# A change to a kernel

A Trainium2 kernel in raw Bass. Each change is traced through the code before it is run; then its result is given, and at the end why.

## The inputs

From the reference program:

~~~python
D_MODEL = 1024
BATCH = 1
SEQ = 1024
DEPTH = 1
DEC_BATCH = 8
DEC_SEQ = 1
PAST_LEN = 8192
PAGE_SIZE = 128
H_RET = 8
DK_RET = 64
DV_RET = 64
RET_WIDTH = H_RET * DV_RET
RET_CHUNK = 128
RET_ROPE_BASE = 10000.0
H_ATT = 8
HD_ATT = 64
ATT_WIDTH = H_ATT * HD_ATT
ATT_ROPE_THETA = 500000.0
ROT_DIMS = HD_ATT // 4
DILATIONS = ((128, 1), (512, 4), (2048, 16))
WINDOW_MAX = 2048
Q_BLOCK = 128
MIX_WIDTH = RET_WIDTH + ATT_WIDTH
PROJ_WIDTH = 4 * RET_WIDTH + 3 * ATT_WIDTH
PROJ_SPLITS = (RET_WIDTH, 2 * RET_WIDTH, 3 * RET_WIDTH, 4 * RET_WIDTH,
               4 * RET_WIDTH + ATT_WIDTH, 4 * RET_WIDTH + 2 * ATT_WIDTH)
D_FF = 2816
CONV_W = 3
PLE_DIM = 256
LN_EPS = 1e-5
ALPHA = (2 * DEPTH) ** 0.25
BETA = (8 * DEPTH) ** -0.25
kernel_name = "hymba_retnet_dilated_convffn_step"
_drawn_inputs = setup_inputs
def setup_inputs(seed: int = 0) -> dict:
    key = jax.random.key(seed)
    ks = jax.random.split(key, 22)
    f32 = jnp.float32
    win_buf = min(WINDOW_MAX, PAST_LEN)
    two_f = 2 * D_FF
    def nrm(k, shape, scale):
        return jax.random.normal(k, shape, f32) * scale
    return {
        'x_prompt': nrm(ks[0], (BATCH, SEQ, D_MODEL), 1.0),
        'x_sample': nrm(ks[1], (DEC_BATCH, DEC_SEQ, D_MODEL), 1.0),
        'cache_k_win': nrm(ks[2], (DEPTH, DEC_BATCH, win_buf, H_ATT, HD_ATT), 1.0),
        'cache_v_win': nrm(ks[3], (DEPTH, DEC_BATCH, win_buf, H_ATT, HD_ATT), 1.0),
        'state_ret': nrm(ks[4], (DEPTH, DEC_BATCH, H_RET, DK_RET, DV_RET), 0.5),
        'state_conv': nrm(ks[5], (DEPTH, DEC_BATCH, CONV_W - 1, two_f), 1.0),
        'p_prompt': nrm(ks[6], (DEPTH, BATCH, SEQ, PLE_DIM), 1.0),
        'p_sample': nrm(ks[7], (DEPTH, DEC_BATCH, DEC_SEQ, PLE_DIM), 1.0),
        'ln_in_g': 1.0 + nrm(ks[8], (D_MODEL,), 0.02),
        'ln_in_b': nrm(ks[9], (D_MODEL,), 0.02),
        'w_in': nrm(ks[10], (DEPTH, D_MODEL, PROJ_WIDTH), D_MODEL ** -0.5),
        'w_out': nrm(ks[11], (DEPTH, MIX_WIDTH, D_MODEL), BETA * MIX_WIDTH ** -0.5),
        'ln1_g': 1.0 + nrm(ks[12], (DEPTH, D_MODEL), 0.02),
        'ln1_b': nrm(ks[13], (DEPTH, D_MODEL), 0.02),
        'w_up': nrm(ks[14], (DEPTH, D_MODEL, two_f), D_MODEL ** -0.5),
        'conv_w': nrm(ks[15], (DEPTH, CONV_W, two_f), CONV_W ** -0.5),
        'conv_b': nrm(ks[16], (DEPTH, two_f), 0.02),
        'w_down': nrm(ks[17], (DEPTH, D_FF, D_MODEL), BETA * D_FF ** -0.5),
        'w_ple_gate': nrm(ks[18], (DEPTH, D_MODEL, D_MODEL), D_MODEL ** -0.5),
        'w_ple_proj': nrm(ks[19], (DEPTH, PLE_DIM, D_MODEL), BETA * PLE_DIM ** -0.5),
        'ln2_g': 1.0 + nrm(ks[20], (DEPTH, D_MODEL), 0.02),
        'ln2_b': nrm(ks[21], (DEPTH, D_MODEL), 0.02),
    }
def setup_inputs(seed=0):
    import zlib
    import numpy as np
    out = dict(_drawn_inputs(seed))
    spreads = {}
    factors = {'ln1_g': 2.824, 'ln1_b': 2.692, 'conv_b': 6.469, 'ln2_g': 2.943, 'ln2_b': 2.748}
    for name, (base, spread) in spreads.items():
        noise = np.random.default_rng([zlib.crc32(name.encode()), seed]).standard_normal(out[name].shape)
        drawn = base * np.exp(spread * noise) if base else spread * noise
        out[name] = __import__('jax').numpy.asarray(drawn.astype(out[name].dtype))
    for name, factor in factors.items():
        out[name] = (out[name] * factor).astype(out[name].dtype)
    return out
~~~

## The kernel

This version passes the check below. Parts that the changes do not touch are left out, as marked.

~~~python
from contextlib import ExitStack
import numpy as np
import concourse.bass as bass
from concourse import mybir
F32 = mybir.dt.float32
F16 = mybir.dt.float16
ALU = mybir.AluOpType
ACT = mybir.ActivationFunctionType
AX_X = mybir.AxisListType.X
ds = bass.ds
P = 128
D = 1024
SEQ = 1024
NB = 8
NT = SEQ // P
KD = D // P
H = 8
E = 64
HP = H // 2
# ... lines 20 to 24 left out
PLE = 256
EPS = 1e-5
ALPHA = 2.0 ** 0.25
S_ACT = 16.0
S_W = 64.0
UNSCALE = 1.0 / (S_ACT * S_W)
ATT_SCALE = E ** -0.5
NEG = -1e30
BASE = 4
PASSES = ((0, 0), (0, 1), (1, 0))
def build(nc, x_prompt, x_sample, cache_k, cache_v, state_ret, state_conv, p_prompt, p_sample,
# ... lines 36 to 40 left out
    with outer:
        stage = ["all"]
        def sb(stack, name, shape, dt=F32):
            return stack.enter_context(nc.sbuf_tensor(f"{stage[0]}_{name}", shape, dt))
        own, before = [], []
# ... lines 46 to 78 left out
        CW = sb(outer, "CW", [P, 4, 2 * NCH])
# ... lines 80 to 82 left out
        WS = sb(outer, "WS", [P, 2, 2, KD, 512], F16)
# ... lines 84 to 95 left out
        with ExitStack() as st:
# ... lines 97 to 113 left out
            with nc.Block() as block:
                @block.sync
                def _(sp):
# ... lines 117 to 121 left out
                    def load_w(c):
                        sp.wait_ge(w_free, BASE + c + 1)
                        for k in range(2):
                            sp.dma_start(STG[:, c % 2, k].rearrange("p (j n) -> p j n", j=4),
                                         w_in_v[:, 2 * c + k, 0:4, 0, :]).then_inc(w_in_s[c % 2], 16)
# ... lines 127 to 149 left out
                def _(dve):
                    nc.vector.memset(EPSC[:], -0.5).then_inc(stats_seen, 1)
                    def stats(t, u, n, sem, count):
# ... lines 153 to 159 left out
                        nc.vector.tensor_scalar(VE[:n, u:u + 1], MV[:n, u, 1:2], EPS, None, ALU.add).then_inc(var_ready, 1)
# ... lines 161 to 167 left out
                    def low(t, n, b):
                        dve.wait_ge(hi_ready, BASE + t + 1)
                        nc.vector.scalar_tensor_tensor(
                            HT[:, 1, :, ds(t * P, n)], PS[:, b:b + 2].rearrange("p b (k n) -> p (b k) n", k=4)[:, :, :n],
                            S_ACT, HT[:, 0, :, ds(t * P, n)], ALU.mult, ALU.subtract).then_inc(lo_ready, 1)
                    def split(c):
                        dve.wait_ge(whi, BASE + c + 1)
                        nc.vector.scalar_tensor_tensor(WS[:, 0, 1, 2 * c:2 * c + 2], STG[:, c % 2], S_W,
                                                       WS[:, 0, 0, 2 * c:2 * c + 2], ALU.mult, ALU.subtract).then_inc(w_free, 1)
# ... lines 177 to 202 left out
                def _(pool):
# ... lines 204 to 206 left out
                    def scale(t, u, n):
                        pool.wait_ge(var_ready, BASE + t + 1)
                        nc.gpsimd.tensor_tensor(RSTD[:n, u:u + 1], VE[:n, u:u + 1], EPSC[:n, 0:1], ALU.pow).then_inc(rstd_ready, 1)
                    def shift(t, u, n):
# ... lines 211 to 213 left out
                        nc.gpsimd.tensor_tensor(HS[:n, u], XN[:n, u], LNP[:n, 1], ALU.add).then_inc(h_ready, 1)
# ... lines 215 to 248 left out
                def _(act):
                    def high(t, u, n):
                        act.wait_ge(h_ready, BASE + t + 1)
                        nc.scalar.activation(HRES[:n, t], HS[:n, u], ACT.Copy).then_inc(h_copied, 1)
                        act.wait_ge(turned, BASE + t + 1)
                        nc.scalar.activation(HT[:, 0, :, ds(t * P, n)],
                                             PS[:, 2 * u:2 * u + 2].rearrange("p b (k n) -> p (b k) n", k=4)[:, :, :n],
                                             ACT.Copy, scale=S_ACT).then_inc(hi_ready, 1)
                    def split(c):
                        act.wait_ge(w_in_s[c % 2], BASE + 32 * (c // 2) + 32)
                        nc.scalar.activation(WS[:, 0, 0, 2 * c:2 * c + 2], STG[:, c % 2], ACT.Copy,
                                             scale=S_W).then_inc(whi, 1)
# ... lines 261 to 277 left out
        with ExitStack() as st:
# ... lines 279 to 327 left out
            with nc.Block() as block:
                @block.sync
                def _(sp):
# ... lines 331 to 346 left out
                    sp.wait_ge(state_ready, BASE + HP * NT)
# ... lines 348 to 350 left out
                    sp.wait_ge(zs_out, BASE + 16 * HP + 32)
                    clear_before(sp)
                @block.tensor
                def _(pe):
                    def body(pe, p, kind):
                        slot = p % 2
                        for s in range(nsteps(kind)):
                            if kind != "after":
# ... lines 359 to 367 left out
                                for k in range(KD):
                                    for a, b in PASSES:
                                        mm = nc.tensor.matmul(Z(s)[:n], HT[:, a, k, s * P:s * P + n],
                                                              WS[:, slot, b, k, :], start=(k == 0 and (a, b) == (0, 0)),
# ... lines 372 to 374 left out
                            if t is not None:
# ... lines 376 to 381 left out
                            if t is not None:
# ... lines 383 to 388 left out
                                mm.then_inc(scored, 1)
                            q, t = tile_at(s, 3, p, kind)
                            if t is not None:
# ... lines 392 to 404 left out
                            if t is not None:
# ... lines 406 to 410 left out
                def _(act):
                    def body(act, p, kind):
                        cols = 384 if kind == "last" else 512
                        for s in range(nsteps(kind)):
                            if kind != "after":
                                act.wait_ge(halves, BASE + 18 * p + 2 * s + 2)
                                if s < NT:
# ... lines 418 to 420 left out
                                    nc.scalar.activation(V[:, s], Z(s)[:, 256:384], ACT.Copy, scale=UNSCALE)
                                    nc.scalar.activation(G[:, s], Z(s)[:, 384:512], ACT.Silu, scale=UNSCALE).then_inc(v_ready, 1)
                                else:
                                    act.wait_ge(zs_out, BASE + 16 * p)
                                    nc.scalar.activation(ZS[:NB, 256:384], Z(s)[:NB, 256:384], ACT.Copy, scale=UNSCALE)
                                    nc.scalar.activation(ZS[:NB, 384:512], Z(s)[:NB, 384:512], ACT.Silu,
                                                         scale=UNSCALE).then_inc(v_ready, 1)
                            q, t = tile_at(s, 1, p, kind)
                            if t is not None:
                                act.wait_ge(z_turned, BASE + 8 * q + t + 1)
                                act.wait_ge(scored, BASE + 8 * q + t - 1)
# ... lines 432 to 434 left out
                            if t is not None:
                                act.wait_ge(r_turned, BASE + 8 * q + t + 1)
                                nc.scalar.activation(MT[:, 0, q, t * P:(t + 1) * P], RB, ACT.Copy, scale=S_ACT).then_inc(rhi, 1)
                            if s in (1, 3, 5, 7) and kind != "after":
# ... lines 439 to 442 left out
                                nc.scalar.activation(WS[:, (p + 1) % 2, 0, 2 * c:2 * c + 2, 0:cols], STG[:, c % 2, :, 0:cols],
                                                     ACT.Copy, scale=S_W).then_inc(whi, 1)
                    staggered(body)(act)
                @block.vector
                def _(dve):
                    nc.vector.memset(STATE[:], 0.0).then_inc(state_zero, 1)
                    dve.wait_ge(state_zero, BASE + 1)
                    def turn_pairs(p, s, n, out):
# ... lines 451 to 459 left out
                        nc.vector.tensor_tensor(o[:, :, 0], c[:, :, 0], d[:, :, 1], ALU.subtract).then_inc(rotated, 1)
                        nc.vector.tensor_tensor(o[:, :, 1], c[:, :, 1], d[:, :, 0], ALU.add).then_inc(rotated, 1)
                    def body(dve, p, kind):
                        cols = 384 if kind == "last" else 512
                        for s in range(nsteps(kind)):
# ... lines 465 to 473 left out
                            if t is not None:
# ... lines 475 to 481 left out
                            if t is not None:
                                dve.wait_ge(scored, BASE + 8 * q + t + 1)
# ... lines 484 to 487 left out
                            if t is not None:
                                dve.wait_ge(out_ready, BASE + 8 * q + t + 1)
                                for h in range(2):
                                    r = slice(h * E, (h + 1) * E)
                                    mm = nc.vector.scalar_tensor_tensor(STATE[r, q, h * E:(h + 1) * E], STATE[r, q, h * E:(h + 1) * E],
                                                                        GCH[r, q:q + 1] if isinstance(q, int) else GCH[r, ds(q, 1)],
                                                                        UB[r, h * E:(h + 1) * E], ALU.mult, ALU.add)
# ... lines 495 to 502 left out
                                nc.vector.tensor_scalar(VE[:], MV[:, :, 1], EPS, None, ALU.add).then_inc(var_ready, 1)
                            qu, u = tile_at(s, 4, p, kind)
                            if u is not None:
                                dve.wait_ge(rhi, BASE + 8 * qu + u + 1)
                                nc.vector.scalar_tensor_tensor(MT[:, 1, qu, u * P:(u + 1) * P], RB, S_ACT,
                                                               MT[:, 0, qu, u * P:(u + 1) * P], ALU.mult, ALU.subtract).then_inc(rlo, 1)
                            if s in (1, 3, 5, 7) and kind != "after":
                                c = s // 2
                                dve.wait_ge(whi, BASE + 4 * p + c + 1)
                                nc.vector.scalar_tensor_tensor(WS[:, (p + 1) % 2, 1, 2 * c:2 * c + 2, 0:cols], STG[:, c % 2, :, 0:cols],
                                                               S_W, WS[:, (p + 1) % 2, 0, 2 * c:2 * c + 2, 0:cols],
                                                               ALU.mult, ALU.subtract).then_inc(w_free, 1)
                            if t is not None:
                                dve.wait_ge(rstd_ready, BASE + 8 * q + t + 1)
                                for h in range(2):
                                    nc.vector.tensor_scalar(RN[:, h * E:(h + 1) * E], OB[:, h * E:(h + 1) * E], MV[:, h, 0:1],
                                                            RSTD[:, h:h + 1], ALU.subtract, ALU.mult).then_inc(normed, 1)
# ... lines 520 to 524 left out
                def _(pool):
                    count_from_base(pool)
                    with pool.Fori(0, HP * NT) as n:
                        pool.wait_ge(var_ready, BASE + n + 1)
                        nc.gpsimd.tensor_tensor(RSTD[:], VE[:], EPSC[:], ALU.pow).then_inc(rstd_ready, 1)
        tables.close()
        end_stage()
        stage[0] = "attention"
# ... lines 533 to 539 stand in the diff
            T1 = sb(st, "T1", [P, 64])
            T2 = sb(st, "T2", [P, 64])
# ... lines 542 to 550 stand in the diff
            SUM = sb(st, "SUM", [P, 4])
            RCP = sb(st, "RCP", [P, 4])
            Z, OB = PS[:, 0:2], PS[:, 6:8]
            def S(h):
                return PS[:, 2 + 2 * h:4 + 2 * h].rearrange("p b n -> p (b n)")
# ... lines 556 to 561 stand in the diff
             p_hi, p_lo, o_ready, mhi, mlo, w_free, whi, scaled) = sems(
                "tab_in z_ready copied halves rotated qk_hi qk_lo v_hi v_lo scored masked neg_ready exp_ready rcp_ready "
                    "p_hi p_lo o_ready mhi mlo w_free whi scaled")
            w_in_s = sems("w_in_s0 w_in_s1")
            out_st = sems("out_st0 out_st1 out_st2 out_st3")
            qk_turned = sems("qk_turned0 qk_turned1")
            p_turned = sems("p_turned0 p_turned1 p_turned2 p_turned3")
            def split_of(g):
# ... lines 570 to 575 stand in the diff
                    return WS[:, c // 4, :, 2 * (c % 4):2 * (c % 4) + 2], STG[:, c % 2]
                return WS[:, (p + 1) % 2, :, 2 * c:2 * c + 2, 0:384], STG[:, c % 2, :, 0:384]
            with nc.Block() as block:
                @block.sync
                def _(sp):
                    sp.sem_inc(w_free, 2)
                    for dst, src in ((ROPE, c_rope_att), (MASK, c_mask)):
                        sp.dma_start(dst[:], src).then_inc(tab_in, 16)
                    def load_w(p, c):
                        sp.wait_ge(w_free, BASE + 4 * p + c + 1)
                        if p == HP - 1:
                            sp.dma_start(STG[:, c % 2], w_out[0, c * P:(c + 1) * P].rearrange("p (c n) -> p c n", c=2)).then_inc(w_in_s[c % 2], 16)
                            return
                        for k in range(2):
                            sp.dma_start(STG[:, c % 2, k, 0:384].rearrange("p (j n) -> p j n", j=3),
                                         w_in_v[:, 2 * c + k, 4:7, p + 1, :]).then_inc(w_in_s[c % 2], 16)
                    def turn_qk(g):
                        i, p, q = tile_of(g)
                        if i is not None:
                            sp.wait_ge(qk_lo, BASE + i + 1)
                            sp.wait_ge(qk_turned[i % 2], BASE + 16 * (i // 2))
                            if p >= 2:
                                sp.wait_ge(scored, BASE + NT * (p - 1))
                            sp.dma_start_transpose(QKT[:, p % 2, q], QK16[:, i % 2].rearrange("p a n -> p (a n)")).then_inc(qk_turned[i % 2], 16)
                    def store(g):
                        if not 0 <= g < NG:
# ... lines 602 to 604 left out
                        for j, pr, sm in ((1, kwin_p, kwin_s), (2, vwin_p, vwin_s)):
                            cols = slice(j * P, (j + 1) * P)
                            if s < NT:
                                sp.dma_start(pr.rearrange("a b (t p) h e -> p (a b t) (h e)", p=P)[:, s, p * P:(p + 1) * P],
                                             QKV[:, g % 4, cols]).then_inc(out_st[g % 4], 16)
                            else:
                                sp.dma_start(sm.rearrange("a b t h e -> (a b t) (h e)")[:, p * P:(p + 1) * P],
                                             QKV[:NB, g % 4, cols]).then_inc(out_st[g % 4], 16)
                        if s == NT:
# ... lines 614 to 641 stand in the diff
                @block.gpsimd
                def _(pool):
                    count_from_base(pool)
                    for g in range(NG):
                        i, p, q = tile_of(g)
                        if i is None:
                            continue
                        pool.wait_ge(rotated, BASE + 2 * g + 2)
                        if i >= 2:
                            pool.wait_ge(qk_turned[i % 2], BASE + 16 * (i // 2))
                        nc.gpsimd.tensor_scalar(QK16[:, i % 2, 0], QKV[:, g % 4, 0:256], 1.0, None, ALU.mult).then_inc(qk_hi, 1)
                        pool.wait_ge(qk_hi, BASE + i + 1)
# ... lines 654 to 662 stand in the diff
                        p, s = divmod(g, NT + 1)
                        n = P if s < NT else NB
                        if s == 0:
                            pe.wait_ge(w_free, BASE + 4 * p + 2)
                        if g >= 2:
                            pe.wait_ge(copied, BASE + g - 1)
                        for k in range(KD):
                            for a, b in PASSES:
                                mm = nc.tensor.matmul(Z[:n, g % 2, 0:384], HT[:, a, k, s * P:s * P + n],
                                                      WS[:, p % 2, b, k, 0:384], start=(k == 0 and (a, b) == (0, 0)),
                                                      stop=(k == KD - 1 and (a, b) == (1, 0)))
                        mm.then_inc(z_ready, 1)
                    def score(g):
                        i, p, q = tile_of(g)
                        if i is None:
# ... lines 678 to 681 left out
                        pe.wait_ge(masked, BASE + 2 * i)
# ... lines 683 to 690 left out
                        mm.then_inc(scored, 1)
                    def values(g):
                        i, p, q = tile_of(g)
                        if i is None:
                            return
                        for h in range(2):
                            x = 2 * i + h
                            pe.wait_ge(p_turned[x % 4], BASE + 16 * (x // 4 + 1))
                        pe.wait_ge(v_lo, BASE + i + 1)
                        if q % 4 == 0 and i >= 8:
                            pe.wait_ge(mlo, BASE + i // 4 - 1)
                        for kb in range(q + 1):
# ... lines 703 to 709 stand in the diff
                    for g in range(NG + LP):
                        if g < NG:
                            project(g)
                        score(g - LS)
# ... lines 714 to 742 stand in the diff
                                act.wait_ge(w_in_s[c % 2], BASE + 64 * p + 32 * (c // 2) + 32)
# ... lines 744 to 749 stand in the diff
                        if g >= NG:
                            return
                        s = g % (NT + 1)
                        n = P if s < NT else NB
                        act.wait_ge(z_ready, BASE + g + 1)
                        if g >= 4:
                            act.wait_ge(out_st[g % 4], BASE + stored(g))
                            act.wait_ge(v_lo, BASE + g - 3 - (g - 4) // (NT + 1) - (1 if (g - 4) % (NT + 1) == NT else 0))
                        nc.scalar.activation(QKV[:n, g % 4], Z[:n, g % 2, 0:384], ACT.Copy, scale=UNSCALE).then_inc(copied, 1)
                    def out(g):
                        i, p, q = tile_of(g)
                        if i is not None and q % 4 == 3:
# ... lines 762 to 808 stand in the diff
                            dst, src = weights(p, c)
                            nc.vector.scalar_tensor_tensor(dst[:, 1], src, S_W, dst[:, 0], ALU.mult, ALU.subtract).then_inc(w_free, 1)
                    def rotate(g):
                        if g >= NG:
                            return
                        s = g % (NT + 1)
                        n = P if s < NT else NB
                        dve.wait_ge(copied, BASE + g + 1)
                        dve.wait_ge(rotated, BASE + 2 * g)
                        o = QKV[:n, g % 4, 0:256].rearrange("p (g e) -> p g e", g=4)
# ... lines 819 to 823 left out
                        dve.wait_ge(halves, BASE + 2 * g + 2)
                        nc.vector.tensor_tensor(o[:, :, 0:8], c[:, :, 0], d[:, :, 1], ALU.subtract).then_inc(rotated, 1)
                        nc.vector.tensor_tensor(o[:, :, 8:16], c[:, :, 1], d[:, :, 0], ALU.add).then_inc(rotated, 1)
                    def out(g):
                        i, p, q = tile_of(g)
                        if i is not None and q % 4 == 3:
                            dve.wait_ge(mhi, BASE + i // 4 + 1)
# ... lines 831 to 840 stand in the diff
        end_stage()
        stage[0] = "samples"
        R8 = NB * H
        PAT = 3
        LOG3 = float(np.log(3.0)) / ATT_SCALE
        with ExitStack() as st:
            ROW = sb(st, "ROW", [P, 7, E])
# ... lines 848 to 865 left out
            MX = sb(st, "MX", [P, 2])
            SUM = sb(st, "SUM", [P, 2])
# ... lines 868 to 870 left out
            (tab_in, row_in, ss_in, k_free, v_free, s_done, s_turned, sr_ready, chain, exp_done, p_turned, pbd_ready,
             pv_done, var_ready, rstd_ready, ret_done, att_done, state_out, ms_turned, mhi, new_ready,
             half_sums, summed, pbd_zero, pool_c) = sems(
                "tab_in row_in ss_in k_free v_free s_done s_turned sr_ready chain exp_done p_turned pbd_ready "
# ... lines 875 to 878 left out
            def mix_parts(odd, j):
                r = slice(odd * E, (odd + 1) * E)
                src = MPS[r, j * R8:(j + 1) * R8].rearrange("p (b k t) -> p t k b", b=NB, t=2)[:, odd]
                return src, MTS[r, :, j * HP:(j + 1) * HP]
# ... lines 883 to 890 left out
            with nc.Block() as block:
# ... lines 892 to 928 left out
                def _(pool):
# ... lines 930 to 942 left out
                    nc.gpsimd.tensor_tensor(SS[:], SS[:], OUTER[:], ALU.add).then_inc(new_ready, 1)
# ... lines 944 to 946 left out
                    while w > 1:
                        then(nc.gpsimd.tensor_tensor(OUTER[:, 0:w], OUTER[:, 0:w], OUTER[:, w:2 * w], ALU.add))
                        w //= 2
                    nc.gpsimd.tensor_tensor(OUTER[:, 0], OUTER[:, 0], OUTER[:, 1], ALU.add).then_inc(half_sums, 1)
# ... lines 951 to 955 left out
                def _(dve):
# ... lines 957 to 971 left out
                    then(nc.vector.reduce_sum(MX[:R8, 1:2], QN[:R8], AX_X))
                    then(nc.vector.tensor_scalar(SR[:R8, PAT * P:], MX[:R8, 1:2], LOG3, None, ALU.add))
                    dve.wait_ge(s_turned, BASE + 1)
                    then(nc.vector.tensor_copy(SR[:R8, 0:PAT * P], SPS))
                    then(nc.vector.reduce_max(MX[:R8, 0:1], SR[:R8], AX_X))
                    nc.vector.tensor_scalar(SUM[:R8, 1:2], MX[:R8, 0:1], -ATT_SCALE, None, ALU.mult).then_inc(sr_ready, 1)
                    dve.wait_ge(exp_done, BASE + 1)
                    then(nc.vector.reciprocal(MX[:R8, 0:1], SUM[:R8, 0:1]))
                    nc.vector.tensor_scalar(SR[:R8], SR[:R8], MX[:R8, 0:1], None, ALU.mult).then_inc(sr_ready, 1)
                    dve.wait_ge(p_turned, BASE + 1)
# ... lines 982 to 988 left out
                    nc.vector.tensor_scalar(VE[:R8], MV[:R8, 1:2], EPS, None, ALU.add).then_inc(var_ready, 1)
                    dve.wait_ge(rstd_ready, BASE + 1)
                    then(nc.vector.tensor_scalar(RO[:R8], RPS, MV[:R8, 0:1], RSTD[:R8], ALU.subtract, ALU.mult))
# ... lines 992 to 998 left out
                    for twice in range(2):
                        nc.vector.scalar_tensor_tensor(MIX[:R8, 1, twice], ROW[:R8, 6], SR[:R8, PAT * P:], AO[:R8], ALU.mult,
                                                       ALU.add).then_inc(att_done, 1)
                    dve.wait_ge(mhi, BASE + 4)
                    for odd in range(2):
                        for j in range(2):
                            src, dst = mix_parts(odd, j)
                            nc.vector.scalar_tensor_tensor(dst[:, 1], src, S_ACT, dst[:, 0], ALU.mult, ALU.subtract)
                @block.scalar
                def _(act):
                    act.wait_ge(sr_ready, BASE + 1)
                    nc.scalar.activation(SR[:R8], SR[:R8], ACT.Exp, scale=ATT_SCALE, bias=SUM[:R8, 1:2],
                                         accum_out=SUM[:R8, 0:1]).then_inc(exp_done, 1)
                    act.wait_ge(ms_turned, BASE + 1)
                    for odd in range(2):
                        for j in range(2):
                            src, dst = mix_parts(odd, j)
                            nc.scalar.activation(dst[:, 0], src, ACT.Copy, scale=S_ACT).then_inc(mhi, 1)
                @block.tensor
                def _(pe):
# ... lines 1019 to 1031 left out
                    mm.then_inc(p_turned, 1)
# ... lines 1033 to 1050 left out
        with ExitStack() as st:
# ... lines 1052 to 1056 left out
            PR = sb(st, "PR", [P, 2, PLE])
# ... lines 1058 to 1074 left out
            with nc.Block() as block:
                @block.sync
                def _(sp):
# ... lines 1078 to 1083 left out
                    for u in range(2):
                        sp.dma_start(PR[:, u], p_prompt[0, 0, u * P:(u + 1) * P]).then_inc(p_in[u], 16)
# ... lines 1086 to 1088 left out
                    with sp.Fori(1, NT // 2) as i:
                        for u in range(2):
                            sp.wait_ge(p_turned, BASE + 2 * i + u - 1)
                            sp.dma_start(PR[:, u], p_prompt[0, 0, ds((2 * i + u) * P, P)]).then_inc(p_in[u], 16)
                    sp.wait_ge(p_turned, BASE + NT - 1)
                    sp.dma_start(PR[:NB, 0], p_sample[0, :, 0]).then_inc(p_in[2], 16)
                    clear_before(sp)
                @block.tensor
                def _(pe):
# ... lines 1098 to 1108 left out
                    def turn_p(t, u, n, sem, count):
                        pe.wait_ge(sem, BASE + count)
                        pe.wait_ge(plo, BASE + t)
                        for k in range(PLE // P):
                            mm = nc.tensor.transpose(PB[:, k * P:k * P + n], PR[:n, u, k * P:(k + 1) * P], IDENT[:n, :n])
                        mm.then_inc(p_turned, 1)
# ... lines 1115 to 1156 left out
                def _(act):
                    def split(c, u, i):
                        act.wait_ge(w_in_s[u], BASE + 16 * i + 16)
                        nc.scalar.activation(WG[:, 0, c], STG[:, u], ACT.Copy, scale=S_W).then_inc(whi, 1)
                    def high(t, n):
                        act.wait_ge(h1_ready, BASE + t + 1)
                        nc.scalar.activation(HRES[:n, t], H1[:n], ACT.Copy).then_inc(h1_kept, 1)
                        act.wait_ge(turned, BASE + t + 1)
                        nc.scalar.activation(HT[:, 0, :, ds(t * P, n)], TB.rearrange("p b (k n) -> p (b k) n", k=4)[:, :, :n],
                                             ACT.Copy, scale=S_ACT).then_inc(hi_ready, 1)
                    def high_p(t, u, n):
                        act.wait_ge(p_turned, BASE + t + 1)
                        nc.scalar.activation(PT[:, u, 0, :, 0:n], PB.rearrange("p (k n) -> p k n", k=2)[:, :, :n], ACT.Copy,
                                             scale=S_ACT).then_inc(phi, 1)
                    def gate(t, n):
                        act.wait_ge(gated, BASE + t + 1)
                        act.wait_ge(e_ready, BASE + t)
                        nc.scalar.activation(R[:n], GB[:n].rearrange("p b n -> p (b n)"), ACT.Sigmoid, scale=UNSCALE).then_inc(sig_ready, 1)
# ... lines 1175 to 1182 left out
                    nc.scalar.activation(UW[:, 0, 0], UP, ACT.Copy, scale=S_W).then_inc(up_hi, 1)
# ... lines 1184 to 1195 left out
                def _(pool):
                    count_from_base(pool)
                    pool.wait_ge(ln_in, BASE + 32)
                    def shift(t, n):
# ... lines 1200 to 1204 left out
                        nc.gpsimd.tensor_tensor(H1[:n], R[:n], LNP[:n, 1], ALU.add).then_inc(h1_ready, 1)
# ... lines 1206 to 1209 left out
                def _(dve):
                    def split(c):
                        dve.wait_ge(whi, BASE + c + 1)
                        nc.vector.scalar_tensor_tensor(WG[:, 1, c], STG[:, c % 2], S_W, WG[:, 0, c], ALU.mult,
                                                       ALU.subtract).then_inc(wlo, 1)
                    def norm(t, u, n):
                        dve.wait_ge(mixed, BASE + t + 1)
                        dve.wait_ge(h1_ready, BASE + t)
                        nc.vector.scalar_tensor_tensor(R[:n], HRES[:n, t], ALPHA / UNSCALE, M[u][:n].rearrange("p b n -> p (b n)"),
                                                       ALU.mult, ALU.add).then_inc(r_ready, 1)
# ... lines 1220 to 1226 left out
                        nc.vector.tensor_scalar(VE[:n], MV[:n, 1:2], EPS / UNSCALE ** 2, None, ALU.add).then_inc(var_ready, 1)
                        dve.wait_ge(rstd_ready, BASE + t + 1)
                        nc.vector.tensor_scalar(R[:n], R[:n], MV[:n, 0:1], RSTD[:n], ALU.subtract, ALU.mult).then_inc(xn_ready, 1)
# ... lines 1230 to 1232 left out
                    def low(t, n):
                        dve.wait_ge(hi_ready, BASE + t + 1)
                        nc.vector.scalar_tensor_tensor(HT[:, 1, :, ds(t * P, n)], TB.rearrange("p b (k n) -> p (b k) n", k=4)[:, :, :n],
                                                       S_ACT, HT[:, 0, :, ds(t * P, n)], ALU.mult, ALU.subtract).then_inc(lo_ready, 1)
                    def low_p(t, u, n):
                        dve.wait_ge(phi, BASE + t + 1)
                        nc.vector.scalar_tensor_tensor(PT[:, u, 1, :, 0:n], PB.rearrange("p (k n) -> p k n", k=2)[:, :, :n],
                                                       S_ACT, PT[:, u, 0, :, 0:n], ALU.mult, ALU.subtract).then_inc(plo, 1)
                    def add(t, n):
# ... lines 1242 to 1246 left out
                        nc.vector.scalar_tensor_tensor(HRES[:n, t], HRES[:n, t], ALPHA, R[:n], ALU.mult, ALU.add).then_inc(e_ready, 1)
# ... lines 1248 to 1285 left out
        with ExitStack() as st:
# ... lines 1287 to 1346 left out
            with nc.Block() as block:
# ... lines 1348 to 1454 left out
                def _(act):
                    def up_high(c, u):
                        act.wait_ge(u_in[u], BASE + 16 * (c + u))
                        act.wait_ge(g_ready, BASE + c - 1)
                        nc.scalar.activation(UW[:, u, 0], SU[:, u], ACT.Copy, scale=S_W).then_inc(uhi, 1)
                    def step(c, u, l, final, g):
                        if not final:
                            up_high(c + 1, 1 - u)
                        for x, ready in ((0, a_ready), (1, g_ready)):
# ... lines 1464 to 1468 left out
                            nc.scalar.activation(CB[:, x], U(x)[:, 2, T3 - NB:], ACT.Identity, scale=CWS[:, 2, ch],
                                                 bias=CW[:, 3, ch]).then_inc(first_tap, 1)
                            if x == 0:
                                act.wait_ge(d_in[u], BASE + 8 * (c - u) + 16)
                                act.wait_ge(parts_done, BASE + g)
                                nc.scalar.activation(WD[0][:, l], SD[:, u], ACT.Copy, scale=S_W).then_inc(dhi, 1)
# ... lines 1475 to 1487 left out
                def _(pool):
                    count_from_base(pool)
                    def low(c, u, l, final):
                        pool.wait_ge(hi_ready, BASE + c + 1)
                        nc.gpsimd.tensor_tensor(HG[:, 1, l, :], PRD[:], HG[:, 0, l, :], ALU.subtract).then_inc(lo_ready, 1)
                    groups(pool, lambda g, n, last: chunk_loop(pool, g, n, last, low))
                    pool.wait_ge(ln_in, BASE + 48)
                    def scale(t, u, n):
                        pool.wait_ge(var_ready, BASE + t + 1)
                        nc.gpsimd.tensor_tensor(RSTD[:n, u:u + 1], VE[:n, u:u + 1], EPSC[:n, 0:1], ALU.pow).then_inc(rstd_ready, 1)
                    def shift(t, u, n):
                        pool.wait_ge(gained, BASE + t + 1)
                        pool.wait_ge(y_st[u], BASE + 8 * (t - u))
                        nc.gpsimd.tensor_tensor(Y[:n, u], HRES[:n, t], LNP[:n, 1], ALU.add).then_inc(y_ready, 1)
                    ln_tiles(pool, scale, shift)
                @block.vector
                def _(dve):
                    def up_low(c, u):
                        dve.wait_ge(uhi, BASE + c)
                        nc.vector.scalar_tensor_tensor(UW[:, u, 1].rearrange("p k n -> p (k n)"), SU[:, u].rearrange("p k n -> p (k n)"),
                                                       S_W, UW[:, u, 0].rearrange("p k n -> p (k n)"), ALU.mult,
                                                       ALU.subtract).then_inc(su_free, 1)
                    def step(c, u, l, final):
                        if not final:
                            up_low(c + 1, 1 - u)
                        for x in range(2):
# ... lines 1514 to 1516 left out
                            nc.vector.scalar_tensor_tensor(C_from(x, 1), U(x), CWS[:, 1, ch], C_from(x, 1), ALU.mult, ALU.add).then_inc(tap1, 1)
                            nc.vector.scalar_tensor_tensor(CB[:, x].unsqueeze(2), ST[:, 1::2, ch], CW[:, 1, ch], CB[:, x].unsqueeze(2),
                                                           ALU.mult, ALU.add).then_inc(s_tap1, 1)
                            dve.wait_ge(tap1, BASE + 2 * c + x + 1)
                            nc.vector.scalar_tensor_tensor(C_from(x, 2), U(x), CWS[:, 0, ch], C_from(x, 2), ALU.mult, ALU.add).then_inc(conved, 1)
                            dve.wait_ge(s_tap1, BASE + 2 * c + x + 1)
                            nc.vector.scalar_tensor_tensor(CB[:, x].unsqueeze(2), ST[:, 0::2, ch], CW[:, 0, ch], CB[:, x].unsqueeze(2),
                                                           ALU.mult, ALU.add).then_inc(s_conved, 1)
# ... lines 1525 to 1533 left out
                    def add(count, t, u, n):
# ... lines 1535 to 1581 left out
def constants():
# ... lines 1583 to 1601 left out
    mask = np.where(count > 0, np.log(np.maximum(count, 1)) / ATT_SCALE, NEG)
# ... lines 1603 to 1629 left out
~~~

## The check

Each version is built for the chip and then run in the instruction-level simulator with its race detector on. The run must end, and the outputs must be finite and agree with the reference within bounds. A version can fail by a data race, a semaphore race, a deadlock, NaN or inf, wrong values, a read of memory that it has not written, or a refusal by the build. The simulator fills memory that was never written with NaN and refuses most reads of bytes that still belong to an earlier tile.

## Change 1, to the kernel above

~~~diff
--- before.py
+++ after.py
@@ -533,7 +533,7 @@
         with ExitStack() as st:
             NG = HP * (NT + 1)
             NA = HP * NT
-            LS, LP = 2, 4
+            LS, LP = 2, 5
             S_P = 1024.0
             ROPE = sb(st, "ROPE", [P, NT + 1, 2, E // 8])
             MASK = sb(st, "MASK", [P, SEQ])
@@ -542,9 +542,9 @@
             QKV = sb(st, "QKV", [P, 4, 384])
             QK16 = sb(st, "QK16", [P, 2, 2, 256], F16)
             QKT = sb(st, "QKT", [P, 2, NT, 4, P], F16)
-            V16 = sb(st, "V16", [P, 2, 2, NT, P], F16)
+            V16 = (WS[:, 0, :, :, 384:512], sb(st, "V16", [P, 2, NT, P], F16))
             PR = sb(st, "PR", [P, 3, SEQ])
-            P16 = sb(st, "P16", [P, 3, 2 * SEQ], F16)
+            P16 = sb(st, "P16", [P, 4, 2 * SEQ], F16)
             PRT = sb(st, "PRT", [P, 4, 2 * NT, P], F16)
             MX = sb(st, "MX", [P, 4])
             NMX = sb(st, "NMX", [P, 4])
@@ -556,6 +556,11 @@
             def tile_of(g):
                 p, q = divmod(g, NT + 1)
                 return (NT * p + q, p, q) if 0 <= g < NG and q < NT else (None, None, None)
+            def reach(g, lag):
+                i, p, q = tile_of(g - LS - 1)
+                if i is not None:
+                    return 2 * i + 2 - lag
+                return 2 * sum(tile_of(j)[0] is not None for j in range(g - LS))
             def stored(g):
                 return sum(48 if i % (NT + 1) == NT else 32 for i in range(g % 4, g, 4))
             (tab_in, z_ready, copied, halves, rotated, qk_hi, qk_lo, v_hi, v_lo, scored, masked, neg_ready, exp_ready, rcp_ready,
@@ -570,6 +575,8 @@
                 p, s = divmod(g, NT + 1)
                 if g >= NG:
                     return [(4 * (HP - 1) + k, HP - 1, k) for k in (4 + 2 * (g - NG), 5 + 2 * (g - NG)) if k < KD]
+                if p == HP - 1:
+                    return [(4 * p + s - 4, p, s - 4)] if 4 <= s < NT else []
                 return [(4 * p + s // 2, p, s // 2)] if s in (1, 3, 5, 7) else []
             def weights(p, c):
                 if p == HP - 1:
@@ -614,28 +621,24 @@
                             sp.dma_start(scratch[4:7, :, p * P:(p + 1) * P].rearrange("j b n -> b j n"),
                                          QKV[:NB, g % 4].rearrange("b (j n) -> b j n", j=3)).then_inc(out_st[g % 4], 16)
                     def turn_p(g):
-                        i, p, q = tile_of(g)
-                        if i is not None:
-                            for h in range(2):
-                                x = 2 * i + h
-                                sp.wait_ge(p_lo, BASE + x + 1)
-                                if i >= 2:
-                                    sp.wait_ge(o_ready, BASE + i - 1)
-                                sp.dma_start_transpose(PRT[:, x % 4, 0:2 * (q + 1)],
-                                                       P16[:, x % 3, 0:2 * (q + 1) * P]).then_inc(p_turned[x % 4], 16)
-                    for g in range(NG + LP + 1):
+                        for x in range(max(0, reach(g - 1, 2)), reach(g, 2)):
+                            i, q = x // 2, x // 2 % NT
+                            sp.wait_ge(p_lo, BASE + x + 1)
+                            if i >= 2:
+                                sp.wait_ge(o_ready, BASE + i - 1)
+                            sp.dma_start_transpose(PRT[:, x % 4, 0:2 * (q + 1)],
+                                                   P16[:, x % 4, 0:2 * (q + 1) * P]).then_inc(p_turned[x % 4], 16)
+                    for g in range(NG + LP + 2):
                         p, s = divmod(g, NT + 1)
                         turn_qk(g - 1)
                         store(g - 1)
                         if g < NG:
-                            for c in {0: (0, 1), 2: (2,), 4: (3,)}.get(s, ()):
+                            for c in ({0: (0, 1), 5: (2,), 6: (3,), 7: (4,), 8: (5,)} if p == HP - 1 else {0: (0, 1), 2: (2,), 4: (3,)}).get(s, ()):
                                 load_w(p, c)
-                            if p == HP - 1 and s in (6, 8):
-                                load_w(p, 4 + (s - 6) // 2)
                         if g == NG + 1:
                             load_w(HP - 1, 6)
                             load_w(HP - 1, 7)
-                        turn_p(g - LS - 1)
+                        turn_p(g)
                     for u in range(4):
                         sp.wait_ge(out_st[u], BASE + stored(NG + u))
                     clear_before(sp)
@@ -654,9 +657,9 @@
                         nc.gpsimd.tensor_tensor(QK16[:, i % 2, 1], QKV[:, g % 4, 0:256], QK16[:, i % 2, 0], ALU.subtract).then_inc(qk_lo, 1)
                         if p >= 2:
                             pool.wait_ge(o_ready, BASE + NT * (p - 1))
-                        nc.gpsimd.tensor_scalar(V16[:, p % 2, 0, q], QKV[:, g % 4, 256:384], 1.0, None, ALU.mult).then_inc(v_hi, 1)
+                        nc.gpsimd.tensor_scalar(V16[p % 2][:, 0, q], QKV[:, g % 4, 256:384], 1.0, None, ALU.mult).then_inc(v_hi, 1)
                         pool.wait_ge(v_hi, BASE + i + 1)
-                        nc.gpsimd.tensor_tensor(V16[:, p % 2, 1, q], QKV[:, g % 4, 256:384], V16[:, p % 2, 0, q], ALU.subtract).then_inc(v_lo, 1)
+                        nc.gpsimd.tensor_tensor(V16[p % 2][:, 1, q], QKV[:, g % 4, 256:384], V16[p % 2][:, 0, q], ALU.subtract).then_inc(v_lo, 1)
                 @block.tensor
                 def _(pe):
                     def project(g):
@@ -703,7 +706,7 @@
                             for a, b in PASSES:
                                 for h in range(2):
                                     mm = nc.tensor.matmul(OB[h * E:(h + 1) * E, q // 4, (q % 4) * P:(q % 4 + 1) * P],
-                                                          V16[:, p % 2, b, kb, h * E:(h + 1) * E],
+                                                          V16[p % 2][:, b, kb, h * E:(h + 1) * E],
                                                           PRT[:, (2 * i + h) % 4, a * (q + 1) + kb],
                                                           start=(kb == 0 and (a, b) == (0, 0)), stop=(kb == q and (a, b) == (1, 0)))
                         mm.then_inc(o_ready, 1)
@@ -714,29 +717,28 @@
                         values(g - LP)
                 @block.scalar
                 def _(act):
-                    def exponential(g):
-                        i, p, q = tile_of(g)
+                    def exponential(x):
+                        w = (x // 2 % NT + 1) * P
+                        act.wait_ge(neg_ready, BASE + x + 1)
+                        nc.scalar.activation(PR[:, x % 3, 0:w], PR[:, x % 3, 0:w], ACT.Exp, scale=ATT_SCALE,
+                                             bias=NMX[:, x % 4:x % 4 + 1], accum_out=SUM[:, x % 4:x % 4 + 1]).then_inc(exp_ready, 1)
+                    def high(x):
+                        w = (x // 2 % NT + 1) * P
+                        act.wait_ge(rcp_ready, BASE + x + 1)
+                        if x >= 4:
+                            act.wait_ge(p_turned[x % 4], BASE + 16 * (x // 4))
+                        nc.scalar.activation(P16[:, x % 4, 0:w], PR[:, x % 3, 0:w], ACT.Identity,
+                                             scale=RCP[:, x % 4:x % 4 + 1]).then_inc(p_hi, 1)
+                    def soften(g):
+                        i, p, q = tile_of(g - LS - 1)
                         if i is None:
+                            for x in range(max(0, reach(g - 1, 1)), reach(g, 1)):
+                                high(x)
                             return
-                        w = (q + 1) * P
-                        for h in range(2):
-                            x = 2 * i + h
-                            act.wait_ge(neg_ready, BASE + x + 1)
-                            act.wait_ge(p_lo, BASE + x - 3)
-                            nc.scalar.activation(PR[:, x % 3, 0:w], PR[:, x % 3, 0:w], ACT.Exp, scale=ATT_SCALE,
-                                                 bias=NMX[:, x % 4:x % 4 + 1], accum_out=SUM[:, x % 4:x % 4 + 1]).then_inc(exp_ready, 1)
-                    def high(g):
-                        i, p, q = tile_of(g)
-                        if i is None:
-                            return
-                        w = (q + 1) * P
-                        for h in range(2):
-                            x = 2 * i + h
-                            act.wait_ge(rcp_ready, BASE + i + 1)
-                            if x >= 3:
-                                act.wait_ge(p_turned[(x - 3) % 4], BASE + 16 * ((x - 3) // 4 + 1))
-                            nc.scalar.activation(P16[:, x % 3, 0:w], PR[:, x % 3, 0:w], ACT.Identity,
-                                                 scale=RCP[:, x % 4:x % 4 + 1]).then_inc(p_hi, 1)
+                        for x in (2 * i, 2 * i + 1):
+                            exponential(x)
+                            if x > reach(g - 1, 1):
+                                high(x - 1)
                     def split(g):
                         for n, p, c in split_of(g):
                             if p < HP - 1:
@@ -744,6 +746,8 @@
                             else:
                                 act.wait_ge(w_in_s[c % 2], BASE + 64 * p + 16 * (c // 2) + 16)
                             act.wait_ge(z_ready, BASE + (NT + 1) * (p if c < 4 else HP))
+                            if p == HP - 1:
+                                act.wait_ge(o_ready, BASE + NT * p)
                             dst, src = weights(p, c)
                             nc.scalar.activation(dst[:, 0], src, ACT.Copy, scale=S_W).then_inc(whi, 1)
                     def copy(g):
@@ -762,47 +766,50 @@
                             act.wait_ge(o_ready, BASE + i + 1)
                             nc.scalar.activation(MT[:, 0, HP + p, (q - 3) * P:(q + 1) * P], OB[:, q // 4], ACT.Copy,
                                                  scale=S_ACT / S_P).then_inc(mhi, 1)
-                    for g in range(NG + LP + 1):
-                        exponential(g - LS - 1)
+                    for g in range(NG + LP + 2):
+                        soften(g)
                         split(g)
-                        high(g - LS - 1)
                         out(g - LP - 1)
                         copy(g)
                 @block.vector
                 def _(dve):
                     dve.wait_ge(tab_in, BASE + 32)
-                    def mask(g):
-                        i, p, q = tile_of(g)
+                    def mask(x):
+                        w = (x // 2 % NT + 1) * P
+                        dve.wait_ge(scored, BASE + x // 2 + 1)
+                        dve.wait_ge(p_lo, BASE + x - 2)
+                        nc.vector.tensor_tensor_reduce(
+                            out=PR[:, x % 3, 0:w], in0=S(x % 2)[:, 0:w], in1=MASK[:, SEQ - w:SEQ], scale=1.0, scalar=3 * NEG,
+                            op0=ALU.add, op1=ALU.max, accum_out=MX[:, x % 4:x % 4 + 1]).then_inc(masked, 1)
+                        dve.wait_ge(masked, BASE + x + 1)
+                        nc.vector.tensor_scalar(NMX[:, x % 4:x % 4 + 1], MX[:, x % 4:x % 4 + 1], -ATT_SCALE, None,
+                                                ALU.mult).then_inc(neg_ready, 1)
+                    def invert(x):
+                        b = x % 4
+                        dve.wait_ge(exp_ready, BASE + x + 1)
+                        nc.vector.tensor_scalar(SUM[:, b:b + 1], SUM[:, b:b + 1], 1.0 / S_P, None, ALU.mult).then_inc(scaled, 1)
+                        dve.wait_ge(scaled, BASE + x + 1)
+                        nc.vector.reciprocal(RCP[:, b:b + 1], SUM[:, b:b + 1]).then_inc(rcp_ready, 1)
+                    def low(x):
+                        w = (x // 2 % NT + 1) * P
+                        dve.wait_ge(rcp_ready, BASE + x + 1)
+                        dve.wait_ge(p_hi, BASE + x + 1)
+                        nc.vector.scalar_tensor_tensor(P16[:, x % 4, w:2 * w], PR[:, x % 3, 0:w], RCP[:, x % 4:x % 4 + 1],
+                                                       P16[:, x % 4, 0:w], ALU.mult, ALU.subtract).then_inc(p_lo, 1)
+                    def soften(g):
+                        i, p, q = tile_of(g - LS - 1)
                         if i is None:
+                            for x in range(max(0, reach(g - 1, 1)), reach(g, 1)):
+                                invert(x)
+                            for x in range(max(0, reach(g - 1, 2)), reach(g, 2)):
+                                low(x)
                             return
-                        w = (q + 1) * P
-                        dve.wait_ge(scored, BASE + i + 1)
-                        for h in range(2):
-                            x = 2 * i + h
-                            dve.wait_ge(p_lo, BASE + x - 2)
-                            dve.wait_ge(neg_ready, BASE + x - 3)
-                            nc.vector.tensor_tensor_reduce(
-                                out=PR[:, x % 3, 0:w], in0=S(h)[:, 0:w], in1=MASK[:, SEQ - w:SEQ], scale=1.0, scalar=3 * NEG,
-                                op0=ALU.add, op1=ALU.max, accum_out=MX[:, x % 4:x % 4 + 1]).then_inc(masked, 1)
-                            dve.wait_ge(masked, BASE + x + 1)
-                            nc.vector.tensor_scalar(NMX[:, x % 4:x % 4 + 1], MX[:, x % 4:x % 4 + 1], -ATT_SCALE, None,
-                                                    ALU.mult).then_inc(neg_ready, 1)
-                    def low(g):
-                        i, p, q = tile_of(g)
-                        if i is None:
-                            return
-                        w = (q + 1) * P
-                        b = 2 * (i % 2)
-                        dve.wait_ge(exp_ready, BASE + 2 * i + 2)
-                        nc.vector.tensor_scalar(SUM[:, b:b + 2], SUM[:, b:b + 2], 1.0 / S_P, None, ALU.mult).then_inc(scaled, 1)
-                        dve.wait_ge(scaled, BASE + i + 1)
-                        nc.vector.reciprocal(RCP[:, b:b + 2], SUM[:, b:b + 2]).then_inc(rcp_ready, 1)
-                        for h in range(2):
-                            x = 2 * i + h
-                            dve.wait_ge(rcp_ready, BASE + i + 1)
-                            dve.wait_ge(p_hi, BASE + x + 1)
-                            nc.vector.scalar_tensor_tensor(P16[:, x % 3, w:2 * w], PR[:, x % 3, 0:w], RCP[:, x % 4:x % 4 + 1],
-                                                           P16[:, x % 3, 0:w], ALU.mult, ALU.subtract).then_inc(p_lo, 1)
+                        for x in (2 * i, 2 * i + 1):
+                            mask(x)
+                            if x > max(0, reach(g - 1, 1)):
+                                invert(x - 1)
+                            if x > 1 + max(0, reach(g - 1, 2)):
+                                low(x - 2)
                     def split(g):
                         for n, p, c in split_of(g):
                             dve.wait_ge(whi, BASE + n + 1)
@@ -831,10 +838,9 @@
                             w = MT[:, :, HP + p, (q - 3) * P:(q + 1) * P]
                             nc.vector.scalar_tensor_tensor(w[:, 1], OB[:, q // 4], S_ACT / S_P, w[:, 0], ALU.mult,
                                                            ALU.subtract).then_inc(mlo, 1)
-                    for g in range(NG + LP + 1):
-                        mask(g - LS - 1)
+                    for g in range(NG + LP + 2):
+                        soften(g)
                         split(g)
-                        low(g - LS - 1)
                         out(g - LP - 1)
                         rotate(g)
         proj.close()
~~~

### Trace

1. Hunks in order.
- `LP` goes from 2+2 to 5, so `values` and `out` run one step later.
- `V16` becomes a pair: the even slot lives in `WS[:, 0, :, :, 384:512]`, the odd slot is a new tile. `P16` goes from 3 to 4 slots.
- `reach(g, lag)` is new: it counts heads x that a lagged stage has finished by step g.
- `split_of` for p = 3 now gives c = 0..3 at s = 4..7.
- SP: `turn_p` walks x by `reach(.., 2)`, the loop has one more step, and the `load_w` steps for p = 3 move.
- Pool and PE: `V16[p % 2][...]`.
- ACT: `exponential`/`high` are per head inside `soften`; `split` gains an `o_ready` wait. DVE: `mask`, `invert`, `low` are per head inside `soften`; `rcp_ready` and `scaled` now count heads.

2. Shapes. `WS` is `[P, 2, 2, KD, 512]`, so `WS[:, 0, :, :, 384:512]` is [P, 2, 8, 128], equal to the new tile's [P, 2, NT, P]. `V16[p % 2][:, 0, q]` is [P, 128] and the matmul operand [P, 64] is contiguous. Space: the old V16 was 2·2·8·128·2 = 8192 bytes, the new one 4096; P16 grows by 2048·2 = 4096. The net is 0 bytes, so space closes.

3. Who else touches `WS[:, 0, :, :, 384:512]`? For p < 3, `weights` writes columns `0:384` and `project` reads `0:384`. The retention stage's last pass used `cols = 384`, and it prefetched the attention weights for p = 0 into `WS[:, 0]` at 0:384. Stage ends separate retention's reads from attention's writes. For p = 3, `weights` returns `WS[:, c // 4, :, 2*(c%4):...]`, all 512 columns: c = 0..3 overwrite slot 0, including V16[0], which held p = 2's values (p = 0 and 2 use it). Hence the new wait `act.wait_ge(o_ready, BASE + NT * p)` with p = 3: o_ready ≥ 24, all of pairs 0..2's `values` done. DVE's lo write waits `whi`, which follows. PE completes matmuls in program order, so the count proves every read done.

4. Is that wait free of a cycle? `values(g - LP)` for i = 23 (g' = 2·9+7 = 25) runs at g = 30, s = 3 of p = 3. The split is first at g = 31 (s = 4). ACT at g = 31 runs `soften(31)` then `split`. PE at 30 needs p_turned for x = 46, 47. Which steps give x = 47? `reach(g, lag)`: with g - 3 = 25, g = 28, i = 23, reach lag 1 is 47, so `high(46)` is done at 28. At g = 29, g - 3 = 26 is s = 8, a None: the sum over j in range(27) is 24 tiles, 48. So `high(47)`, `low(46)`, `low(47)` drain at 29. Turned at SP's g = 29. PE step 30 can then proceed, before ACT's step 31.

5. `reach` by hand. g ≤ 2: g - 3 < 0, None, the sum over range(g-2) is 0 for g ≤ 2. g = 3: i = 0, 2 - lag, so lag 1 gives 1, lag 2 gives 0. ACT at g = 3: x = 0: exponential(0); `0 > reach(2,1) = 0` false. x = 1: exponential(1), high(0). g = 4: reach(3,1) = 1; x = 2: exp(2), high(1); x = 3: exp(3), high(2). reach(4,1) = 3, consistent. g = 11 (g-3 = 8, None): 16; drains high(15). g = 12 (i = 8): reach(11,1) = 16; x = 16: 16 > 16 false; x = 17: high(16). Each head appears once.

6. DVE at g = 3: mask(0); 0 > 0 false; 0 > 1 false. x = 1: mask(1); invert(0); 1 > 1 false. g = 4: reach(3,1) = 1, reach(3,2) = 0. x = 2: mask(2), invert(1), 2 > 1 so low(0). x = 3: mask(3), invert(2), low(1). reach(4,2) = 2, matching lows 0, 1. g = 11: reach(10,2) = 14, reach(11,2) = 16: low(14), low(15); invert(15). g = 12: x = 16: 16 > 16 no, 16 > 17 no; x = 17: invert(16), 17 > 17 no. Correct. The tail: g = 38 has g-3 = 35, None, sum over range(36) = 64; g-4 = 34 gives i = 31, so the drain is at g = 38 (35 is the s = 8 tile). At g = 39, tile_of(36) is None and both reaches are 64, so nothing is left.

7. Does `mask`'s `p_lo ≥ x - 2` hold in order? mask(3) needs p_lo 1, low(0), issued in the x = 2 turn. mask(x) at x = 16 needs 14 of 16. Each is earlier on DVE. PR slot x % 3: mask(x) follows low(x-3), the last reader; `p_lo` x-2 means lows 0..x-3 done. `low(x-3)` waits `p_hi` x-2, so high(x-3) has also read PR.

8. ACT/DVE interplay. low(0) at x = 2 needs p_hi 1: high(0) after exp(1), which needs neg_ready 2 from mask(1). high(0) needs rcp_ready 1 from invert(0), after mask(1). invert(1) needs exp_ready 2, after mask(1). No cycle: ACT's exp(2) needs mask(2), issued before low(0).

9. Small slots, x % 4. mask(x) overwrites MX and NMX of x-4; exp(x-4) read NMX. p_lo ≥ x-2 implies exp(x-4) done. SUM: exp(x) writes slot x-4, last read by invert(x-4)'s reciprocal; neg_ready x+1 comes from a DVE instruction after mask(x)'s p_lo wait, and low(x-4) waited rcp_ready x-3. RCP: invert(x) rewrites what high(x-4) and low(x-4) read; DVE passed p_lo ≥ x-2 in mask(x). The removed waits `p_lo x-3` on ACT and `neg_ready x-3` on DVE are thus covered transitively: exp reads mask's output after `neg_ready`.

10. P16 slot x % 4: high(x) waits `p_turned[x % 4] ≥ 16·(x//4)`, meaning turns of x-4 and earlier in that slot done; the transpose is the last reader. low(x-4) writing the lo half precedes that turn by p_lo. Each count is exact because turn x+4 in the slot needs p_lo x+5. For deadlock: high(4) at g = 5 needs turn(0), on SP at reach(4,2) = 2, step 4. high(6) with x = 6 at g = 6 needs turn(2) at SP's step 5 (reach(5,2) = 4). Across a drain, high(15) at 11 needs turn(11) : reach(9,2) = 12, step 9.

11. PRT: turn(x) with i waits o_ready ≥ i-1, that is values(i-2). Turns of i occur at step g_i+4 (both 2i and 2i+1, since lag 2), where values(i-2) ran at PE step g_{i-2}+5 ≤ g_i+3. SP blocking: store, turn_qk and load_w in the same step depend on older work. turn_qk(g-1) needs qk_lo and, for p ≥ 2, scored. PE's `values` at step g needs turns from SP step g-1; PE's score needs `qk_turned` of SP step g-1. Consistent.

12. PE's `masked ≥ 2i` in `score` guards S; mask(x) reads `S(x % 2)`, h = x % 2, right. score(i) at PE step g_i+2 needs mask(2i-1), DVE step g_i+2; DVE there needs ACT's high and SP turns of earlier heads, whose PE need is values(i-6 or so). PE at step g-1 supplies them.

13. Pool's V16 guard: `p >= 2` waits o_ready ≥ 8(p-1). For q = 0 at p = 2, g = 18: o_ready 8 needs values(i = 7) at PE step 12. For p = 3: 16, values at g' = 16, step 21, before g = 27. Closes.

14. `load_w` for p = 3: count w_free ≥ 12+c+1 with initial +2 means STG slot c%2 freed by split n = 12+c-2. c = 0, 1 at s = 0 need splits 10, 11 (p = 2, s = 5, 7). c = 2 at s = 5 needs split 12 (s = 4): w_free 15. c = 3 at s = 6 needs split 13 (s = 5); c = 4 at s = 7 needs 14 (s = 6); c = 5 at s = 8 needs 15 (s = 7). c = 6, 7 at NG+1 need 16, 17, split at g = NG. ACT's split c = 2 at s = 6 follows the load at s = 5.

15. Does SP stall circularly on load c = 2 at g = 32? It waits for split 12 at ACT step 31, which needs o_ready 24 (PE step 30), met by SP turns of step 29. PE step 30 also has project, needing `copied` 29, ACT step 28. Sound. Split c = 4, 5 at g = 36 waits z_ready 36 and loads at 34, 35. c = 6, 7 at g = 37: the load at SP step 37 needs w_free 20, DVE step 36. The split writes WS slot 1 after all projections; V16[1] is now a separate tile.

16. `project` for p = 3 waits w_free ≥ 14: splits 0..11, since initial 2. The split of slot 0 for c < 4 waits z_ready 27, p = 2's projections done. Good.

17. `out`: OB bank q // 4; PE's wait `mlo ≥ i//4 - 1` for q%4 == 0. out at g - 6, after `values` at g - 5. values(i = 8) at g' = 9, step 14, needs mlo 1: out(3) at DVE step 9. i = 12: mlo 2, out(7) at step 13, values at step 18. ACT step g: out waits o_ready i+1, PE step g-1. The last out is g' = 34 at g = 40, and the loops run to NG+LP+1 = 42-1 = 40+2: range(43) covers it. PE's range(41) covers values(34) at 39.

18. QKV reuse: `copy` waits `out_st` and v_lo unchanged; SP's `store` calls and Pool's reads of QKV unchanged. Operands are of the same kinds as before; Identity with an AP scale remains on ACT.

19. Nothing found fails. The riskiest access is the p = 3 weight split over V16's even slot, closed by `act.wait_ge(o_ready, BASE + NT * p)`; the next is the P16 slot reuse, closed by the `p_turned` wait in `high`. The forecast is a pass, with some doubt left for tight step ordering across engines.

Verdict before the run: it passes the check (chance of passing: 83 in 100).

### Result

The version passed the check. It also gave the right result on a Trainium2 chip.

## Why change 1 passed

A near version deadlocked:

~~~text
DeadlockException: Deadlock detected!
simulate(): machine quiescent with 8 timeline(s) still parked — deadlock:
  Core 0: DVE waits for ACT, ACT waits for SP, SP waits for DVE.
  The program has branches, so an instruction said to be still to come may never run.
  Core 0: DVE is stuck at I-8348 (TensorScalarPtr, kernel.py:819): attention_whi (Sem172) is 16 and must be >= 17. ACT I-7361 (Activation, kernel.py:754) would add 1, but comes 2 instructions after I-7357, where ACT is stuck; 7 more instructions would add to it.
[cut]
~~~

From that version to this one:

~~~diff
--- before.py
+++ after.py
@@ -634,8 +634,6 @@
                         store(g - 1)
                         if g < NG:
-                            for c in {0: (0, 1), 2: (2,), 4: (3,)}.get(s, ()):
+                            for c in ({0: (0, 1), 5: (2,), 6: (3,), 7: (4,), 8: (5,)} if p == HP - 1 else {0: (0, 1), 2: (2,), 4: (3,)}).get(s, ()):
                                 load_w(p, c)
-                            if p == HP - 1 and s in (6, 8):
-                                load_w(p, 4 + (s - 6) // 2)
                         if g == NG + 1:
                             load_w(HP - 1, 6)
~~~

The place most easily broken is weight split 12, now at g = 31, which the new `act.wait_ge(o_ready, BASE + NT * p)` holds back until the even `V16` slot inside `WS` is free. At p = 3 it needs `o_ready` 24, so pair 2's last `values` must finish first. That needs the probability turns of x = 46 and 47, which SP issues in `turn_p` at g = 29, after any `load_w` of that step.

The near version called `load_w(3, 2)` at s = 2, g = 29. It waits `w_free` ≥ BASE + 15, so weight split 12, which now falls at g = 31. SP therefore stops before turning 46 and 47. DVE reaches split 12 and waits for `whi` 17 (BASE 4 + 12 + 1), as printed. ACT waits for SP, likely in `high(50)`, whose `p_turned` wait needs the turn of 46. That wait lies just before the split; the message does not name it.

In this version `5: (2,)` puts the load at g = 32, after the turns of steps 29 to 31. `values` at PE step 30 and split 12 at step 31 can then complete.

The deciding rule comes from the code and the message: SP runs its list in order, so a wait must not stand before an instruction its own release needs. The near version on a chip: not run.

The trace in hindsight. Step 15 decided it: the load at g = 32 waits for split 12, which needs `o_ready` 24, PE step 30 and the turns of SP step 29. Step 4 supplies those turns' times and step 14 the counts. The final step ranked the slot overwrite highest, while the near version's failure was the placement of the load, also closed in step 15.

False in step 17: "NG+LP+1 = 42-1 = 40+2". NG + LP + 1 is 36 + 5 + 1 = 42, the last step of range(43). The coverage conclusion stands. Step 1's "the loop has one more step" is also short: with `LP` at 5 the range grows from 36 + 4 + 1 = 41 to 36 + 5 + 2 = 43, two more steps; nothing later rests on it.

Step 3's "Stage ends separate retention's reads from attention's writes" rests on the end of retention's `with nc.Block() as block:`. The pass settles in the simulator the doubt about tight step ordering.

To carry over. When a change moves the work that frees a buffer to a later step or behind a new wait, recheck where each load into that buffer stands in its issuing engine's queue: its slot-free wait must not precede instructions on that queue which the freeing work depends on.
